# A change to a kernel

A Trainium2 kernel in raw Bass. Each change is traced through the code before it is run; then its result is given, and at the end why.

## The inputs

From the reference program:

~~~python
D_MODEL = 1024
BATCH = 1
SEQ = 512
DEPTH = 2
GRID_W = 64
CTX_LEN = 256
N_MIXERS = 2
N_ATTN_LAYERS = (DEPTH + N_MIXERS - 1) // N_MIXERS
N_RET_LAYERS = DEPTH // N_MIXERS
HEAD_DIM = 64
N_HEADS = D_MODEL // HEAD_DIM
N_KV_HEADS = N_HEADS // 4
GQA_GROUP = N_HEADS // N_KV_HEADS
WINDOW = 128
ATTN_BLOCK = 128
ATTN_PROJ = (N_HEADS + 2 * N_KV_HEADS) * HEAD_DIM
RET_HEADS = D_MODEL // 256
RET_QK_DIM = D_MODEL // RET_HEADS
RET_V_DIM = 2 * D_MODEL // RET_HEADS
RET_VWIDTH = 2 * D_MODEL
RET_CHUNK = 128
RET_PROJ = 2 * D_MODEL + 2 * RET_VWIDTH
D_FF = -(-8 * D_MODEL // (3 * 256)) * 256
ROPE_BASE = 10000.0
EPS = 1e-6
NEG_INF = -1e30
HY_WIDTH = D_MODEL // 4
HY_GROUPS = 4
ATT_WIDTH = D_MODEL // 2
ATT_HEADS = 4
ATT_HEAD_DIM = ATT_WIDTH // (2 * ATT_HEADS)
POOL_WINDOWS = (2, 4, 8, 16)
POOL_WIDTH = D_MODEL - HY_WIDTH - ATT_WIDTH
POOL_GROUP = POOL_WIDTH // len(POOL_WINDOWS)
IN_WIDTH = 3 * HY_WIDTH + 3 * ATT_WIDTH + POOL_WIDTH
ROPE_THETA = 500000.0
def setup_inputs(seed=0):
    out = dict(first_inputs(seed))
    for name, value in second_inputs(seed + 1).items():
        if name != "x":
            out[name + "_2"] = value
    return out
def setup_inputs(seed=0):
    import zlib
    import numpy as np
    out = dict(_drawn_inputs(seed))
    spreads = {}
    factors = {'norm1_g': 4.291,
     'norm2_g': 4.164,
     'attn_q_norm': 8.0,
     'attn_k_norm': 8.0,
     'attn_sink': 8.0,
     'ret_gn_g': 6.874,
     'hy_conv_b_2': 3.981,
     'hy_fb1_2': 5.807,
     'hy_freq1_2': 5.002,
     'hy_fb2_2': 4.341,
     'hy_freq2_2': 5.056,
     'att_lq1_2': 8.0,
     'att_lk1_2': 4.78,
     'att_lk2_2': 9.41,
     'att_subln_g_2': 3.531,
     'pool_b_2': 7.455,
     'pool_scale_2': 3.926,
     'moe_bgc_2': 5.582,
     'moe_bgf_2': 28.236,
     'ple_bg_2': 27.55,
     'att_lq2_2': 3.278}
    for name, (base, spread) in spreads.items():
        noise = np.random.default_rng([zlib.crc32(name.encode()), seed]).standard_normal(out[name].shape)
        drawn = base * np.exp(spread * noise) if base else spread * noise
        out[name] = jnp.asarray(drawn.astype(out[name].dtype))
    for name, factor in factors.items():
        out[name] = (out[name] * factor).astype(out[name].dtype)
    return out
~~~

## The kernel

This version passes the check below. Parts that the changes do not touch are left out, as marked.

~~~python
import itertools
import math
from contextlib import ExitStack
import numpy as np
import concourse.bass as bass
from concourse import mybir
from concourse.alu_op_type import AluOpType as ALU
F32 = mybir.dt.float32
F32R = mybir.dt.float32r
ACT = mybir.ActivationFunctionType
AX = mybir.AxisListType
P = 128
D = 1024
S = 512
L = 256
# ... lines 16 to 32 left out
NB = 13056
# ... lines 34 to 54 left out
UNITS = _plan()
# ... lines 56 to 64 left out
    def then_inc(self, sem, by):
        return self
NOTHING = Nothing()
class Engine:
    def __init__(self, e):
        self.e, self.met, self.at = e, {}, ()
    def wait_ge(self, sem, value):
        if self.met.get(sem.name, 0) < value:
            self.met[sem.name] = value
            if self.e is not None:
                self.e.wait_ge(sem, value)
    def matmul(self, o, w, x, first, last):
        return NOTHING if self.e is None else self.e.matmul(o, w, x, start=first, stop=last)
# ... lines 78 to 80 left out
        return NOTHING if self.e is None else self.e.matmul(o, x, ident, start=first, stop=False, is_transpose=True)
    def activation(self, *a, **k):
        return NOTHING if self.e is None else self.e.activation(*a, **k)
    def tensor_copy(self, *a):
        return NOTHING if self.e is None else self.e.tensor_copy(*a)
    def tensor_tensor(self, *a):
        return NOTHING if self.e is None else self.e.tensor_tensor(*a)
# ... lines 88 to 93 left out
    def reciprocal(self, o, x):
        return NOTHING if self.e is None else self.e.reciprocal(o, x)
# ... lines 96 to 99 left out
    def memset(self, o, v):
        return NOTHING if self.e is None else self.e.memset(o, v)
# ... lines 102 to 106 left out
        return NOTHING if self.e is None else self.e.dma_start(o, i, cond=used)
# ... lines 108 to 119 left out
        return 0 if self.e is None else self.e.value_load(x, min_val=low, max_val=high)
# ... lines 121 to 125 left out
    def done(self, *events, by=1):
        self.n += by
        for event in events:
            self.table[event] = self.n
        return self.sem, by
    def mark(self, event):
        self.table[event] = self.n
    def at(self, event):
        return self.sem, self.value(event)
    def value(self, event):
        return self.table[event] if self.sure else self.table.get(event, 0)
    def now(self):
        return self.sem, self.n
class Ring:
    def __init__(self, aps):
        self.aps, self.n, self.place, self.back, self.before = aps, 0, {}, {}, ()
# ... lines 142 to 156 left out
def build(nc, io, out):
    ctx = ExitStack()
    with ctx:
# ... lines 160 to 175 left out
        BF = sb("BF", [P, NB])
# ... lines 177 to 180 left out
        ALL = nc.alloc_sbuf_tensor_at("ALL", [P, (nc.sbuf_base - xf_at) // 4], F32, offset=xf_at)
        scr_at = nc.sbuf_base
        SCR = sb("SCR", [P, 9, 512])
        PRM = sb("PRM", [P, NPRM])
        SCRR = nc.alloc_sbuf_tensor_at("SCRR", [P, 9, 512], F32R, offset=scr_at)
        IDT = sb("IDT", [P, P])
        MEAN = {n: sb(f"MEAN{n}", [P, P]) for n in (128, 512, 1024)}
        BD64 = sb("BD64", [P, P])
        SM = sb("SM", [P, 1100])
        IDR = sb("IDR", [P, P], F32R)
# ... lines 191 to 197 stand in the diff
        PSF = PS[:, :, :].rearrange("p a b -> p (a b)")
        XS = [XF[:, 0:4096].rearrange("p (k t) -> p k t", k=8), XF[:, 4096:6144].rearrange("p (k t) -> p k t", k=8)]
# ... lines 200 to 211 left out
        pe_done, act_done, dve_done, pool_done = (signal("s_" + n) for n in ("pe", "act", "dve", "pool"))
# ... lines 213 to 219 left out
        bank = ring([PS[:, i, :] for i in range(8)])
# ... lines 221 to 231 left out
        EPS6, EPS5, ONE = sm(1), sm(1), sm(1)
# ... lines 233 to 295 left out
        def hi_upto(act, event, last=len(UNITS)):
            while W.high < len(UNITS):
# ... lines 298 to 307 left out
                act.activation(hi, W.raw_aps[W.raw[u]], ACT.Copy).then_inc(*act_done.done(("hi", u)))
        def lo_upto(pool, event, last=len(UNITS)):
            while W.next_low < len(UNITS):
                u = W.next_low
                if W.plain[u]:
                    W.next_low += 1
                    continue
                if u > last or W.left_at(u) > pe_done.value(event):
                    return
                W.next_low += 1
                hi, lo = W.parts[W.part[u]]
                pool.wait_ge(*act_done.at(("hi", u)))
                pool.tensor_tensor(lo, W.raw_aps[W.raw[u]], hi.bitcast(F32), ALU.subtract).then_inc(*pool_done.done(("lo", u)))
# ... lines 321 to 337 left out
        def act_constants(act, name, place, at, event):
            src = io[name]
            act.dma_start(BF[:, at:at + src.shape[1]], src).then_inc(*const_in[place].done(event, by=16))
# ... lines 341 to 345 left out
        def pe_project(pe, key, kt, parts, x, ready=None, freed=None):
            outs = [take_bank(pe, key + (j,), n) for j, _, n in parts]
            for k in range(kt):
# ... lines 349 to 360 left out
                for i, (o, (hi, lo)) in enumerate(zip(outs, xs)):
                    events = [key + (parts[i][0],)] if k == kt - 1 else []
                    events += left() if i == len(parts) - 1 else []
                    m = pe.matmul(o, w[1], hi, False, k == kt - 1)
                    if events:
                        m.then_inc(*pe_done.done(*events))
        def pe_project_pair(pe, keys, parts, ready):
# ... lines 368 to 370 left out
            for i, k in itertools.product(range(len(parts)), range(8)):
                j = parts[i][0]
                for z, key in enumerate(keys):
# ... lines 374 to 379 left out
                    events = [key + (j,), *([("unit", u)] if i == len(parts) - 1 else [])] if k == 7 else []
                    three(pe, outs[z][i], [x[:, k * P:(k + 1) * P] for x in unit], h_pair(k, j), k == 0, k == 7, events)
        def pe_outputs(pe, key, kt, parts, x, ready, order=None):
            order = order or range(kt)
            outs = [[take_bank(pe, key + (m, j), n) for j, _, n in parts] for m in range(2)]
            for k, m in itertools.product(range(kt), range(2)):
# ... lines 386 to 393 left out
                for i, (o, (hi, lo)) in enumerate(zip(outs[m], xs)):
                    events = [key + (m, parts[i][0])] if k == kt - 1 else []
                    events += left() if i == len(parts) - 1 else []
                    t = pe.matmul(o, w[1], hi, False, k == kt - 1)
                    if events:
                        t.then_inc(*pe_done.done(*events))
            for m in range(2, 8):
                pe_project(pe, key + (m,), kt, parts, lambda k, j: x(order[k], j))
        def three(pe, o, w, x, first, last, events=()):
# ... lines 403 to 405 left out
            if events:
                m.then_inc(*pe_done.done(*events))
# ... lines 408 to 514 left out
        def free_h(eng, s):
            eng.wait_ge(*pe_done.at(("h used", s)))
# ... lines 517 to 580 left out
        def sp_ada(sp, a, b):
            for m in range(a, b):
                if m >= 40:
                    sp.wait_ge(*pe_done.at(("ada", m - 8)))
                elif m >= 32:
                    sp.wait_ge(*pe_done.at(("q", 7, 1)))
                elif m >= 19:
                    sp.wait_ge(*pe_done.at(("ada", m - 3)))
                elif m >= 12:
                    sp.wait_ge(*pe_done.at(("ada", m - 12)))
                sp.dma_start(ada_slot(m), io["ada0"][m]).then_inc(*ada_in[m % 12].done(("ada", m), by=16))
# ... lines 592 to 594 left out
        def pe_ada_tile(pe, m):
            b, k = divmod(m, 8)
            pe.wait_ge(*ada_in[m % 12].at(("ada", m)))
            for c in range(4):
                t = pe.matmul(ada_sums(b)[32 * c:32 * c + 32, :], cact[k], ada_slot(m)[:, 256 * c:256 * c + 256], k == 0, k == 7)
            t.then_inc(*pe_done.done(("ada", m)))
# ... lines 601 to 614 left out
        def pe_ada_turn(pe, b):
            if b < 2:
                take_bank(pe, ("adaT", b))
            if b == 3:
                pe.wait_ge(*dve_done.at(("ada", 2)))
            pe.wait_ge(*act_done.at(("ada", b)))
# ... lines 621 to 623 left out
        def act_start(act):
            act.dma_start(PRM[:, :], io["prm"]).then_inc(*prm_in.done(by=16))
            act.dma_start(IDT[:, :], io["ident"]).then_inc(*prm_in.done("all", by=16))
# ... lines 627 to 632 left out
            act.activation(IDR[:, :], IDT[:, :], ACT.Copy).then_inc(*act_done.done("idr"))
        def act_ada_row(act, b):
            act.wait_ge(*pe_done.at(("ada", 8 * b + 7)))
            act.activation(ada_row(b), ada_sums(b), ACT.Copy).then_inc(*act_done.done(("ada", b)))
            if b < 2:
                bank.give(("ada", b), act_done.now())
        def act_ada(act):
# ... lines 640 to 656 left out
            act.wait_ge(*pe_done.at(("ada", 13)))
# ... lines 658 to 663 left out
        def dve_ada(dve):
            dve.memset(EPS6, 1e-6).then_inc(*dve_done.done())
            dve.memset(EPS5, 1e-5).then_inc(*dve_done.done())
            dve.memset(ONE, 1.0).then_inc(*dve_done.done())
# ... lines 668 to 720 left out
        def pool_ada(pool):
            lo_upto(pool, "start", 1)
            for k in range(8):
                for j, _, n in XP:
                    pool_norm(pool, "att", k, j, n)
        COS, SIN = BF[:, 0:512], BF[:, 512:1024]
        MSK = BF[:, 1024:1280].rearrange("p (a b) -> p a b", a=2)
        MSR = BFR[:, 12800:13056].rearrange("p (a b) -> p a b", a=2)
# ... lines 729 to 743 stand in the diff
        dmaxr = SM[:, 840:864].bitcast(F32R)
        ONER = WG[:, 0, 0:P]
        HEADS = [("k", m) for m in range(2)] + [("q", m) for m in range(8)]
        def hn(i, role, j):
            if role == "q1":
                v = fin(i)
            else:
                c = 768 * int(role == "rr")
                v = flat[:, 1536 + c:2304 + c] if not 0 < i < 4 else BF[:, HN_AT[i - 1] + c:HN_AT[i - 1] + 768 + c]
# ... lines 753 to 787 left out
        def pe_project_to(pe, outs, key, kt, parts, x, ready, ks=None):
            for k in ks or range(kt):
# ... lines 790 to 797 left out
                for i, (o, (j, _, n)) in enumerate(zip(outs, parts)):
                    hi, lo = x(k, j)
                    events = [key + (j,)] if k == kt - 1 else []
                    events += left() if i == len(parts) - 1 else []
                    t = pe.matmul(o, w[1], hi, False, k == kt - 1)
                    if events:
                        t.then_inc(*pe_done.done(*events))
        def head_bank(key, j):
            n = (S, L)[j]
            return bank.of(key + (j,))[:, 0:n] if HEADS.index(key) < 4 else PS[:, 6 + j, 0:n]
        def mean_bank(key, j):
# ... lines 809 to 815 stand in the diff
                if i < 4:
                    take_bank(pe, ("hm", key, j), n)
# ... lines 818 to 829 stand in the diff
            i = HEADS.index(key)
# ... lines 831 to 836 left out
        def act_head_root(act, key):
            i = HEADS.index(key)
# ... lines 839 to 843 left out
        def act_keys(act, m):
# ... lines 845 to 847 left out
            act.activation(KHH[0:64, 2 * m, :], f[0:64, :], ACT.Copy).then_inc(*act_done.done())
            act.activation(KHH[64:128, 2 * m + 1, :], f[64:128, :], ACT.Copy).then_inc(*act_done.done(("khi", m)))
            act.activation(KHH[64:128, 2 * m, :], f[0:64, :], ACT.Copy).then_inc(*act_done.done())
            act.activation(KHH[0:64, 2 * m + 1, :], f[64:128, :], ACT.Copy).then_inc(*act_done.done(("keys", m)))
# ... lines 852 to 863 left out
        def act_queries(act, g, m):
            i = 2 + 2 * g + m
            act.wait_ge(*pool_done.at(("head", ("q", 2 * g + m), 0)))
            act.wait_ge(*dve_done.at(("head", ("q", 2 * g + m), 1)))
            if g:
                act.wait_ge(*pe_done.at(("st", g - 1, len(TILES) - 1)))
            act.activation(QS[0:64, m, :], fin(i)[0:64, :], ACT.Copy).then_inc(*act_done.done())
            act.activation(QS[64:128, 2 + m, :], fin(i)[64:128, :], ACT.Copy).then_inc(*act_done.done(("queries", g, m)))
# ... lines 872 to 880 left out
        def dve_head(dve, key):
            i = HEADS.index(key)
            for j, _, n in XP:
# ... lines 884 to 890 left out
                dve.tensor_scalar(hn(i, "q1", j), head_bank(key, j), pc("kn" if key[0] == "k" else "qn"), None, ALU.mult
                                  ).then_inc(*dve_done.done(("hq1", key, j)))
                if i < 4:
                    bank.give(key + (j,), dve_done.now())
        def dve_head_root(dve, key):
            i = HEADS.index(key)
            for j, _, n in XP:
                rr, q1 = hn(i, "rr", j), hn(i, "q1", j)
                dve.wait_ge(*act_done.at(("hrr", key, j)))
                dve.reciprocal(rr, rr).then_inc(*dve_done.done())
# ... lines 901 to 917 left out
        def key_tiles(blk):
            lo, hi, nl = span(blk)
            return [4, 5] + list(range(lo, hi))
        def masked(blk, kt):
            return None if blk >= 4 or kt >= 4 or kt == blk else int(kt > blk)
        TILES = [(blk, jt) for blk in range(6) for jt in range(len(key_tiles(blk)))]
        LAST = {blk: max(t for t, (b, jt) in enumerate(TILES) if b == blk) for blk in range(6)}
        def place_of(hh):
            return hh // 2 + 2 * (hh % 2)
        def pe_max(pe, g, it):
# ... lines 928 to 934 left out
                pe.wait_ge(*dve_done.at(("mx", g, it - 2)))
# ... lines 936 to 942 stand in the diff
            if nl:
                t = pe.matmul(PSF[:, o + 512:o + 512 + nl], w, k[:, lo * P:hi * P], True, False)
                edges = [kt for kt in range(lo, hi) if masked(blk, kt) is not None]
                for kt in edges:
                    c = o + 512 + (kt - lo) * P
                    t = pe.matmul(PSF[:, c:c + P], IDR[:, :], MSR[:, masked(blk, kt), :], False, kt == edges[-1])
            t.then_inc(*pe_done.done(("ms", g, it)))
        def pe_scores(pe, g, t):
            blk, jt = TILES[t]
            kt, o = key_tiles(blk)[jt], PS[:, t % 3, :]
# ... lines 953 to 958 left out
            if t >= 3:
                pe.wait_ge(*act_done.at(("exp", g, t - 3)))
            pe.matmul(o, ONER, DG[blk % 2], True, False)
            if masked(blk, kt) is not None:
# ... lines 963 to 983 stand in the diff
            pe_head_mean(pe, ("k", 0))
# ... lines 985 to 998 left out
                    pe.wait_ge(*count)
# ... lines 1000 to 1007 stand in the diff
                        pe_ada_pair(pe, ADA_AT[g, it])
# ... lines 1009 to 1012 left out
                    if g and it >= 5 and it % 2 and (it - 5) // 2 < OUT_EARLY[g - 1]:
                        pe_att_out(pe, g - 1, (it - 5) // 2)
                for t in range(len(TILES) + 2):
                    if t < len(TILES):
# ... lines 1017 to 1022 stand in the diff
                        pe_next_head(pe, g, 1, range(8))
                    if g < 3 and t == 11:
                        pe_head_mean(pe, ("q", 2 * g + 3))
                if g == 2:
# ... lines 1027 to 1032 stand in the diff
        ADA_ROW_AT = {(0, 2): 2, (0, 4): 3, (3, 1): 4, (3, 4): 5}
        ADA_TURN_AT = {(0, 9): 2, (0, 20): 3, (3, 5): 4, (3, 18): 5}
        ADA_TURNED_AT = {(0, 10): 2, (0, 21): 3, (3, 6): 4, (3, 19): 5}
        def pe_ada_pair(pe, m):
            if m == 24:
                pe.wait_ge(*act_done.at(("ada", 2)))
            elif m == 32:
                for j in range(2):
                    pe.wait_ge(*dve_done.at(("hq1", ("q", 7), j)))
                pe.wait_ge(*act_done.at(("hrr", ("q", 7), 1)))
            elif m == 40:
                for j in range(2):
                    pe.wait_ge(*dve_done.at(("x", "att", 2, j, 2)))
            pe_ada_tile(pe, m)
            pe_ada_tile(pe, m + 1)
        def pe_next_head(pe, g, m, ks):
            key = ("q", 2 * g + 2 + m)
            if ks[0] == 0 and (g or m):
                for j in range(2):
                    pe.wait_ge(*dve_done.at(("hq1", ("q", 2 * g + 1 + m), j)))
                    if m and g:
                        pe.wait_ge(*dve_done.at(("x", "att", g - 1, j, 7)))
                pe.wait_ge(*act_done.at(("hrr", ("q", 2 * g + 1 + m), 1)))
            pe_project_to(pe, [PS[:, 6, :], PS[:, 7, 0:L]], key, 8, XP, h_pair, h_ready("att"), ks)
        OUT_EARLY = (8, 8, 4)
        OUT_LATE = [(2, m) for m in range(4, 8)] + [(3, m) for m in range(8)]
        def out_banks(g, m):
            if (g, m) in OUT_LATE:
                return ((6, 7), (0, 1), (2, 5))[OUT_LATE.index((g, m)) % 3]
            return ((4, 5), (6, 7))[m % 2]
        def pe_att_out(pe, g, m):
            a, b = out_banks(g, m)
            if (g, m) in OUT_LATE:
# ... lines 1066 to 1071 stand in the diff
                    pe.wait_ge(*dve_done.at(("x", "att", *((2, j, 3) if n < 3 else (OUT_LATE[n - 3][0], j, OUT_LATE[n - 3][1])))))
            elif m == 0:
                pe.wait_ge(*dve_done.at(("sv", g, 5)))
                pe.wait_ge(*act_done.at(("hrr", ("q", 2 * g + 3), 0)))
            elif m == 1:
                if g == 2:
                    pe.wait_ge(*dve_done.at(("ada", 4)))
                for j in range(2):
                    pe.wait_ge(*dve_done.at(("hq1", ("q", 2 * g + (4 if g < 2 else 3)), j)))
                pe.wait_ge(*act_done.at(("hrr", ("q", 2 * g + 3), 1)))
            else:
                for j in range(2):
                    pe.wait_ge(*dve_done.at(("x", "att", g, j, m - 2)))
# ... lines 1085 to 1088 left out
        def act_att(act):
            act.wait_ge(*const_in["c_a"].at("c_l0"))
            act.activation(MSR, MSK, ACT.Copy).then_inc(*act_done.done())
            act.wait_ge(*dve_done.at("sides"))
            act.activation(ONER, SM[:, 960:1088], ACT.Copy).then_inc(*act_done.done("masks"))
# ... lines 1094 to 1110 left out
            act_queries(act, 0, 0)
# ... lines 1112 to 1114 left out
            act_queries(act, 0, 1)
            values(4)
# ... lines 1117 to 1124 stand in the diff
                    act_sink(act, g, blk)
                    if g and blk == 3:
                        hi_upto(act, ("att", "out", g - 1, 3, 1))
                if 0 < g < 3:
# ... lines 1129 to 1135 stand in the diff
                        hi_upto(act, ("q", 2 * g + 2, 1))
                    if g < 3 and t == 4:
# ... lines 1138 to 1141 left out
                        hi_upto(act, ("q", 2 * g + 3, 1))
                    if g < 3 and t == 13:
# ... lines 1144 to 1155 stand in the diff
                for j, _, n in XP if g == 3 else ():
                    act_square(act, "ff0", m, j, n, XS[j][:, m, :], dve_done.at(("x", "att", 3, j, m)))
# ... lines 1158 to 1176 stand in the diff
            if g:
                act.wait_ge(*pe_done.at(("o used", g - 1) if g < 3 else "heads"))
# ... lines 1179 to 1195 stand in the diff
            dve_head(dve, ("k", 1))
            dve_head_root(dve, ("q", 0))
            dve_head(dve, ("q", 1))
# ... lines 1199 to 1206 stand in the diff
                        dve_head(dve, ("q", 2 * g + 2))
                    if g and it >= 5 and it % 2 and (it - 5) // 2 < OUT_EARLY[g - 1]:
# ... lines 1209 to 1224 stand in the diff
            for g, m in OUT_LATE:
# ... lines 1226 to 1231 stand in the diff
            blk, hh = it // 4, it % 4
            o, c, nl = 1024 * (it % 2), 4 * blk, span(blk)[2]
# ... lines 1234 to 1236 left out
            if hh == 3:
                dve.wait_ge(*dve_done.now())
                dve.scalar_tensor_tensor(dmaxr[:, c:c + 4], mx[:, c:c + 4], -1.0, sink8[:, 4 * g:4 * g + 4], ALU.mult, ALU.min
                                         ).then_inc(*dve_done.done(("dmax", g, blk)))
# ... lines 1241 to 1257 stand in the diff
                dve.wait_ge(*pe_done.at(key))
                if g:
                    dve.wait_ge(*dve_done.at(("x", "att", g - 1, j, m)))
                x = XS[j][:, m, :]
                dve.scalar_tensor_tensor(x, PS[:, out_banks(g, m)[j], 0:n], mods[0][:, j, 16 + m:17 + m], x, ALU.mult, ALU.add).then_inc(
                    *dve_done.done(("x", "att", g, j, m), ("x", "att", j, m)))
        def pool_diagonals(pool, g, blk):
            c = 4 * blk
            eye = IDT[:, :].unsqueeze(1).to_broadcast([P, 4, P])
            pool.wait_ge(*dve_done.at(("arg", g, blk)))
            n = 6 * g + blk - 2
            if n >= 0:
                pool.wait_ge(*pe_done.at(("st", n // 6, LAST[n % 6])))
# ... lines 1271 to 1286 stand in the diff
            lo_upto(pool, ("k", 1, 1))
            pool_head(pool, ("q", 0))
            lo_upto(pool, ("q", 1, 1))
# ... lines 1290 to 1293 left out
            lo_upto(pool, ("vt", 5), UNITS.index(("att", 7)))
            pool_keys(pool, 0)
            pool_keys(pool, 1)
            for g in range(4):
# ... lines 1298 to 1325 stand in the diff
            o, c = OP[g][0 if blk < 4 else 1], blk * P - (0 if blk < 4 else S)
            pool.wait_ge(*act_done.at(("o", g, blk)))
            pool.tensor_tensor(o.lo[:, :, c:c + P], SV[blk % 2].rearrange("p (a q) -> p a q", a=2), o.hf[:, :, c:c + P],
                               ALU.subtract).then_inc(*pool_done.done(("o", g, blk)))
        A_PAIR = [Pair(12288, 4, S), Pair(16384, 4, L)]
        act_ring = ring([scr(0), scr(1), scr(2), scr(3)])
        ZERO = BF[:, 12544:13056]
# ... lines 1333 to 1349 left out
        def act_ff(act, s, i, parts, before, following, square):
            rms_act(act, s, parts, AB[i][1][1], before)
            act_table(act, ACT.Silu)
            for c, nf in enumerate(CHUNKS):
                for f in range(nf):
                    if s == "ff0":
                        act_zero_rows(act, sum(CHUNKS[:c]) + f)
                        if c == 0 and f == 1:
                            act.wait_ge(*const_in["c_f"].at("crow"))
                            act.activation(BF[:, 9088:11136], BF[:, 9088:11136], ACT.Silu).then_inc(*act_done.done("crow"))
# ... lines 1360 to 1368 left out
                    for j, _, n in parts:
# ... lines 1370 to 1372 left out
                        act.activation(A_PAIR[j].hi[:, f, :], act_ring.of((s, c, f, j))[:, 0:n], ACT.Copy).then_inc(
# ... lines 1374 to 1509 left out
        def act_rot_high(act, h, isk, m):
            act.wait_ge(*pool_done.at(("rqk", h, isk, m, 0)))
            act.activation((kH if isk else qH)[:, m, 0:S], rot_low(isk, m)[0], ACT.Copy).then_inc(
# ... lines 1513 to 1517 left out
        def act_ret_scores(act, h):
            for j in range(6):
                act.wait_ge(*dve_done.at(("st", h, j)))
                act.activation(sH[:, j, :], ST[:, j, :], ACT.Copy).then_inc(*act_done.done(("st", h, j)))
# ... lines 1522 to 1533 left out
        def act_ret(act):
            rms_act(act, "ret", XP, AB[1][0][1], "ff0")
            for h in range(4):
                for isk, m in ret_qk():
                    hi_upto(act, ("rqk", h, isk, m, 0))
                    if isk:
# ... lines 1540 to 1542 left out
                        act.activation(kH[:, m, S:T_ALL], bank.of(("rqk", h, 1, m, 1))[:, 0:L], ACT.Copy).then_inc(
# ... lines 1544 to 1770 left out
        def pe_variance(pe, s):
            o = take_bank(pe, ("mean", s, 0))
            for k in range(8):
                pe.wait_ge(*act_done.at(("sq", s, k, 0)))
                events = [("mean", s, 0)] if k == 7 else []
# ... lines 1776 to 1946 left out
        def pe_late_head(pe, i, m):
            pe.wait_ge(*(act_done.at(("vn", i)) if m == 3 else act_done.at(("qk", i, 3))))
            for k in range(8):
                w = next_block(pe)
                events = [("qk", i, m, 0)] if k == 7 else []
# ... lines 1952 to 2032 left out
        def act_mix(act, i):
# ... lines 2034 to 2078 left out
            for it in range(18):
                for h, j in turned_at(it):
                    act_turned(act, i, h, j)
                if it < 16:
                    for c in range(2):
# ... lines 2084 to 2087 left out
                        act.activation(PB[(2 * it + c) % 6], PS[:, 4 + (2 * it + c) % 4, :], ACT.Exp, bias=nm2[:, q:q + 1],
                                       scale=0.125, accum_out=ss2[:, q:q + 1]).then_inc(*act_done.done(("exp2", i, it, c)))
# ... lines 2090 to 2448 left out
        NBL, TOT, ZZ = SM[:, 512:528], SM[:, 576:592], [SM[:, 528:552], SM[:, 552:576]]
# ... lines 2450 to 2556 left out
        def dve_route(dve, i):
# ... lines 2558 to 2653 left out
            sums, upto = ZZ[0][:, 7:23], ZZ[0][:, 8:24]
# ... lines 2655 to 2985 left out
        def dve_experts(dve, i):
# ... lines 2987 to 3010 left out
            def scale(tl):
# ... lines 3012 to 3274 left out
    for n, (at, w) in PCOLS.items():
# ... lines 3276 to 3339 left out
~~~

## The check

Each version is built for the chip and then run in the instruction-level simulator with its race detector on. The run must end, and the outputs must be finite and agree with the reference within bounds. A version can fail by a data race, a semaphore race, a deadlock, NaN or inf, wrong values, a read of memory that it has not written, or a refusal by the build. The simulator fills memory that was never written with NaN and refuses most reads of bytes that still belong to an earlier tile. The race detector takes semaphore waits and drains, with what follows from them, as order. Queue order serves between TensorE's matmuls and transposes, except in the row-tile case below; on another engine it does not order a compute instruction's write after an earlier compute instruction's read, whatever the distance. It also counts as data races, when nothing orders them, two engines on one PSUM bank and 32-partition quadrant, reads included; two matmuls from different row tiles of one tiling mode into one bank and quadrant; and two Pool instructions in which different Q7 cores both read or both write the same 16 partitions, the cores being counted from each operand's start partition. A wait on an engine's compute instruction covers its earlier compute instructions. Most reads of SBUF or PSUM bytes last written under another tensor's name are refused, padding included.

## Change 1, to the kernel above

~~~diff
--- before.py
+++ after.py
@@ -191,7 +191,9 @@
         TBL = sb("TBL", [P, 64])
         PLACE = sb("PLACE", [P, 8], mybir.dt.uint32)
         WG = sb("WG", [P, 2, 160], F32R)
+        vl_at = nc.sbuf_base
         VL = sb("VL", [P, 3072], F32R)
+        VLX = nc.alloc_sbuf_tensor_at("VLX", [P, 3072], F32, offset=vl_at)
         HD = nc.dram_tensor("placed_in", (NQ * P, D), F32, kind="Internal").ap()
         OD = nc.dram_tensor("placed_out", (NQ * P, D), F32, kind="Internal").ap()
         PS = ctx.enter_context(nc.psum_tensor("PS", [P, 8, 512], F32))
@@ -729,15 +731,15 @@
         KHH, KLL = (BFR[:, a:a + 3072].rearrange("p (g t) -> p g t", g=4) for a in (1280, 4352))
         KHF = BFR[:, 1280:4352].bitcast(F32).rearrange("p (g t) -> p g t", g=4)
         VD = BF[:, 7424:9728].rearrange("p (a c) -> p a c", a=6)
-        PTB = [BF[:, 9728 + 512 * i:10240 + 512 * i] for i in range(4)]
+        PTB = [BF[:, 9728 + 512 * i:10240 + 512 * i] for i in range(4)] + [VLX[:, 512 * i:512 * i + 512] for i in range(4)]
+        KEYSUM = [VLX[:, 2048 + 512 * i:2560 + 512 * i] for i in range(2)]
         DG = [BFR[:, 11776 + 512 * i:12288 + 512 * i] for i in range(2)]
         OP = [[Pair(a, 2, S), Pair(a + 2048, 2, L)] for a in (12288, 12288, 12288, 0)]
         QS = RT[:, 15360:18432].rearrange("p (h t) -> p h t", h=4)
         QF = RTF[:, 15360:18432].rearrange("p (h t) -> p h t", h=4)
         flat = SCR[:, :, :].rearrange("p a b -> p (a b)")
-        ESD = [flat[:, 3072 + 512 * i:3584 + 512 * i] for i in range(2)]
-        SV, REC = [flat[:, 4096 + 256 * i:4352 + 256 * i] for i in range(2)], BF[:, 1024:1280]
-        SIDE = SM[:, 640:832]
+        SV, ODD = [flat[:, 4096 + 256 * i:4352 + 256 * i] for i in range(2)], BF[:, 1024:1280]
+        RCP = [SM[:, 640 + 4 * i:644 + 4 * i] for i in range(2)]
         sinkp, sink8 = sm(16), sm(16)
         mx, arg, es = (SM[:, c:c + 24] for c in (864, 888, 912))
         dmax = SM[:, 840:864]
@@ -809,7 +811,7 @@
             n = (S, L)[j]
             if HEADS.index(key) < 4:
                 return bank.of(("hm", key, j))[:, 0:n]
-            return PS[:, 7, L:S] if j else PS[:, 5, :]
+            return PS[:, 7, L:S] if j else PS[:, 6, :]
         def pe_head_mean(pe, key):
             i = HEADS.index(key)
             for j, _, n in XP:
@@ -818,12 +820,9 @@
                 else:
                     if i > 4:
                         pe.wait_ge(*act_done.at(("hrr", HEADS[i - 1], j)))
-                    if j:
-                        pe.wait_ge(*dve_done.at(("hq1", key, 1)))
-                    if i == 4 and j == 0:
-                        pe.wait_ge(*dve_done.at(("ada", 3)))
+                    pe.wait_ge(*dve_done.at(("hq1", key, j)))
                     if i >= 6 and j == 0:
-                        pe.wait_ge(*dve_done.at(("x", "att", i // 2 - 3, 1, 6)))
+                        pe.wait_ge(*dve_done.at(("x", "att", i // 2 - 3, 0, 7)))
                 pe.wait_ge(*act_done.at(("hsq", key, j)))
                 pe.matmul(mean_bank(key, j), BD64[:, :], hn(i, "sq", j), True, True).then_inc(*pe_done.done(("hm", key, j)))
         def act_head(act, key):
@@ -936,7 +935,7 @@
             elif g:
                 pe.wait_ge(*act_done.at(("exp", g - 1, len(TILES) - 1)))
                 if it:
-                    pe.wait_ge(*dve_done.at(("sv", g - 1, 4)))
+                    pe.wait_ge(*dve_done.at(("united", g - 1, 4)))
             w = QS[r:r + 64, place_of(hh), blk * P:blk * P + P]
             k = KHH[r:r + 64, g, :]
             t = pe.matmul(PSF[:, o + 256:o + 512], w, k[:, S:T_ALL], True, True)
@@ -963,21 +962,71 @@
                 pe.matmul(o, MSR[:, masked(blk, kt), :], IDR[:, :].unsqueeze(1).to_broadcast([P, 4, P]), False, False)
             pe.matmul(o, KHH[:, g, c:c + P], QS[:, :, q:q + P], False, False)
             pe.matmul(o, KLL[:, g, c:c + P], QS[:, :, q:q + P], False, True).then_inc(*pe_done.done(("st", g, t)))
+        def values_at(t):
+            blk, jt = TILES[t]
+            if jt % 2:
+                return [t - 1, t]
+            return [t] if t == LAST[blk] else []
         def pe_values(pe, g, t):
+            for u in values_at(t):
+                blk, jt = TILES[u]
+                kt, z = key_tiles(blk)[jt], jt % 2
+                a = 192 * (g // 2) + 128 * (g % 2)
+                pe.wait_ge(*act_done.at(("exp", g, u)))
+                pe.wait_ge(*act_done.at(("v", kt)))
+                if jt == 0 and blk >= 2:
+                    pe.wait_ge(*dve_done.at(("united", g, blk - 2)))
+                elif jt == 0 and blk == 1 and g:
+                    pe.wait_ge(*dve_done.at(("x", "att", g - 1, 0, OUT_EARLY[g - 1] - 2)))
+                n = len(key_tiles(blk))
+                m = pe.matmul(PS[64 * z:64 * z + 64, 3 + blk % 2, :], VD[:, kt, a:a + 64], PTB[(22 * g + u) % 8], jt < 2, jt >= n - 2)
+                if u == t:
+                    events = [("pv", g, v) for v in values_at(t)]
+                    m.then_inc(*pe_done.done(*events, *([("acc", g, blk)] if t == LAST[blk] else [])))
+        def weight_bank(blk):
+            return PS[:, 5, 256 * (blk % 2):256 * (blk % 2) + 256]
+        def pe_weight_sums(pe, g, blk):
+            pe.wait_ge(*adder(blk)[1].at(("keysum", g, LAST[blk])))
+            if blk >= 2:
+                pe.wait_ge(*dve_done.at(("sv", g, blk - 2)))
+            elif g == 0:
+                pe.wait_ge(*dve_done.at(("ada", 3)))
+            else:
+                pe.wait_ge(*dve_done.at(("sv", g - 1, 5)))
+                pe.wait_ge(*dve_done.at(("x", "att", g - 1, 1, OUT_EARLY[g - 1] - 2)))
+                if g == 3:
+                    pe.wait_ge(*dve_done.at(("ada", 5)))
+            for h in range(4):
+                t = pe.matmul(weight_bank(blk)[:, h:h + 1], KEYSUM[blk % 2][:, h * P:h * P + P], ONE, True, True)
+            t.then_inc(*pe_done.done(("sums", g, blk)))
+        def pe_weight_spread(pe, g, blk):
+            pe.wait_ge(*dve_done.at(("rcp", g, blk)))
+            o, r = weight_bank(blk), RCP[blk % 2]
+            for h in range(4):
+                p = 64 * (h // 2)
+                t = pe.matmul(o[p:p + 64, h % 2 * P:h % 2 * P + P], r[:, h:h + 1].to_broadcast([P, 64]), IDT[:, :], True, True)
+            t.then_inc(*pe_done.done(("spread", g, blk)))
+        SUMS_AT = {LAST[blk] + 4: blk for blk in range(5)}
+        SPREAD_AT = {LAST[blk] + 6: blk for blk in range(4)}
+        def adder(blk):
+            return ("dve", dve_done) if blk == 2 else ("pool", pool_done)
+        def add_keys(eng, name, g, t):
+            if t not in range(len(TILES)):
+                return
             blk, jt = TILES[t]
-            kt, acc = key_tiles(blk)[jt], PS[:, 3 + blk % 2, :]
-            a = 192 * (g // 2) + 64 * (g % 2)
-            pe.wait_ge(*act_done.at(("exp", g, t)))
-            pe.wait_ge(*act_done.at(("v", kt)))
-            if jt == 0 and blk >= 2:
-                pe.wait_ge(*dve_done.at(("sv", g, blk - 2)))
-            elif jt == 0 and blk == 1 and g:
-                pe.wait_ge(*dve_done.at(("x", "att", g - 1, 0, OUT_EARLY[g - 1] - 2)))
-            pe.matmul(acc, VD[:, kt, a:a + P], PTB[t % 4], jt == 0, False).then_inc(*pe_done.done(("pv", g, t)))
-            if t == LAST[blk]:
-                pe.wait_ge(*pool_done.at(("esd", g, blk)))
-                pe.matmul(acc, SIDE[:, 64 * (g % 2):64 * (g % 2) + P], ESD[(6 * g + blk) % 2], False, True).then_inc(
-                    *pe_done.done(("acc", g, blk)))
+            if adder(blk)[0] != name or jt == 0:
+                return
+            done = adder(blk)[1]
+            p = PTB[(22 * g + t) % 8]
+            eng.wait_ge(*act_done.at(("exp", g, t)))
+            if jt == 1:
+                n = 6 * g + blk - 2
+                if n >= 0:
+                    eng.wait_ge(*pe_done.at(("sums", n // 6, n % 6)))
+            else:
+                eng.wait_ge(*done.at(("keysum", g, t - 1)))
+            eng.tensor_tensor(KEYSUM[blk % 2], PTB[(22 * g + t - 1) % 8] if jt == 1 else KEYSUM[blk % 2], p, ALU.add).then_inc(
+                *done.done(("keysum", g, t), *([("keysum", g, t - 1)] if jt == 1 else [])))
         def pe_att(pe):
             pe_head_pair(pe, (("k", 0), ("q", 0)))
             pe_head(pe, ("k", 1), range(3))
@@ -1000,8 +1049,13 @@
             for g in range(4):
                 if 0 < g < 3:
                     pe_next_head(pe, g, 0, range(0, 4))
+                if g:
+                    pe_weight_sums(pe, g - 1, 5)
+                    pe_weight_spread(pe, g - 1, 4)
                 for it in range(24):
                     pe_max(pe, g, it)
+                    if g and it == 1:
+                        pe_weight_spread(pe, g - 1, 5)
                     if 0 < g < 3 and it == 0:
                         pe_next_head(pe, g, 0, range(4, 8))
                     if (g, it) in ADA_AT:
@@ -1017,6 +1071,10 @@
                         pe_scores(pe, g, t)
                     if t >= 2:
                         pe_values(pe, g, t - 2)
+                    if t in SUMS_AT:
+                        pe_weight_sums(pe, g, SUMS_AT[t])
+                    if t in SPREAD_AT:
+                        pe_weight_spread(pe, g, SPREAD_AT[t])
                     if g < 3 and t == 2:
                         pe_head_mean(pe, ("q", 2 * g + 2))
                     if g < 3 and t == 8:
@@ -1027,6 +1085,11 @@
                     pe_done.mark("heads")
             for g, m in OUT_LATE:
                 pe_att_out(pe, g, m)
+                if (g, m) == (2, 4):
+                    pe_weight_sums(pe, 3, 5)
+                    pe_weight_spread(pe, 3, 4)
+                elif (g, m) == (2, 5):
+                    pe_weight_spread(pe, 3, 5)
             pe_done.mark(("h used", "att"))
         ADA_AT = {**{(0, 2 * n): 16 + 2 * n for n in range(4)}, **{(0, 10 + 2 * n): 24 + 2 * n for n in range(4)},
                   **{(3, n): 32 + 2 * n for n in range(4)}, **{(3, 12 + n): 40 + 2 * n for n in range(4)}}
@@ -1066,6 +1129,7 @@
                 n = OUT_LATE.index((g, m))
                 if n == 2:
                     pe.wait_ge(*dve_done.at(("ada", 5)))
+                    pe.wait_ge(*dve_done.at(("sv", 3, 5)))
                 if n < 3:
                     pe.wait_ge(*act_done.at(("exp", 3, len(TILES) - 1)))
                 for j in range(2):
@@ -1117,8 +1181,12 @@
             values(5)
             act_keys(act, 1)
             for g in range(4):
+                if g:
+                    act_fold(act, g - 1, 4)
                 if 0 < g < 3:
                     act_head(act, ("q", 2 * g + 2))
+                if g:
+                    act_fold(act, g - 1, 5)
                 for blk in range(6):
                     if (g, blk) in ADA_ROW_AT:
                         act_ada_row(act, ADA_ROW_AT[g, blk])
@@ -1129,7 +1197,7 @@
                     hi_upto(act, ("att", "out", g - 1, 7, 1))
                 if g == 0:
                     act_head(act, ("q", 2))
-                for t in range(len(TILES) + 6):
+                for t in range(len(TILES) + 4):
                     if t < len(TILES):
                         act_exp(act, g, t)
                     if g < 3 and t == 2:
@@ -1144,12 +1212,15 @@
                         act_head_root(act, ("q", 2 * g + 3))
                     if g < 3 and t == len(TILES):
                         act_queries(act, g + 1, 0)
-                        act_queries(act, g + 1, 1)
                     for blk in range(6):
                         if t - 3 == LAST[blk]:
-                            act_sums(act, g, blk)
-                        if t - 5 == LAST[blk]:
+                            act_odd(act, g, blk)
+                        if t - 8 == LAST[blk]:
                             act_fold(act, g, blk)
+                if g < 3:
+                    act_queries(act, g + 1, 1)
+            act_fold(act, 3, 4)
+            act_fold(act, 3, 5)
             act_table(act, ACT.Sqrt)
             for g, m in OUT_LATE:
                 hi_upto(act, ("att", "out", g, m, 1))
@@ -1158,19 +1229,24 @@
         def act_sink(act, g, blk):
             c = 4 * blk
             act.wait_ge(*dve_done.at(("arg", g, blk)))
+            if g:
+                act.wait_ge(*dve_done.at(("rcp", g - 1, blk)))
             act.activation(es[:, c:c + 4], arg[:, c:c + 4], ACT.Exp).then_inc(*act_done.done(("es", g, blk)))
         def act_exp(act, g, t):
-            if t >= 4:
-                act.wait_ge(*pe_done.at(("pv", g, t - 4)))
+            n = 22 * g + t - 8
+            if n >= 0:
+                blk = TILES[n % 22][0]
+                act.wait_ge(*pe_done.at(("pv", n // 22, n % 22)))
+                act.wait_ge(*adder(blk)[1].at(("keysum", n // 22, n % 22)))
             act.wait_ge(*pe_done.at(("st", g, t)))
-            act.activation(PTB[t % 4], PS[:, t % 3, :], ACT.Exp, scale=0.125).then_inc(*act_done.done(("exp", g, t)))
-        def act_sums(act, g, blk):
-            acc, b = PS[:, 3 + blk % 2, :], 64 * (1 - g % 2)
+            act.activation(PTB[(22 * g + t) % 8], PS[:, t % 3, :], ACT.Exp, scale=0.125).then_inc(*act_done.done(("exp", g, t)))
+        def act_odd(act, g, blk):
+            acc = PS[:, 3 + blk % 2, :]
             act.wait_ge(*pe_done.at(("acc", g, blk)))
             if g or blk:
-                act.wait_ge(*dve_done.at(("sv", g, blk - 1) if blk else ("sv", g - 1, 5)))
-            act.activation(REC[0:64, :], acc[b:b + 64, 0:256], ACT.Copy).then_inc(*act_done.done())
-            act.activation(REC[64:128, :], acc[b:b + 64, 256:512], ACT.Copy).then_inc(*act_done.done(("den", g, blk)))
+                act.wait_ge(*dve_done.at(("united", g, blk - 1) if blk else ("united", g - 1, 5)))
+            act.activation(ODD[0:64, :], acc[64:128, 0:256], ACT.Copy).then_inc(*act_done.done())
+            act.activation(ODD[64:128, :], acc[64:128, 256:512], ACT.Copy).then_inc(*act_done.done(("odd", g, blk)))
         def act_fold(act, g, blk):
             o, c = OP[g][0 if blk < 4 else 1], blk * P - (0 if blk < 4 else S)
             act.wait_ge(*dve_done.at(("sv", g, blk)))
@@ -1179,17 +1255,11 @@
             act.activation(o.hi[:, :, c:c + P], SV[blk % 2].rearrange("p (a q) -> p a q", a=2), ACT.Copy).then_inc(
                 *act_done.done(("o", g, blk)))
         def dve_att(dve):
-            dve.memset(SM[:, 960:1088], 1.0).then_inc(*dve_done.done())
-            dve.memset(SIDE, 0.0).then_inc(*dve_done.done())
+            dve.memset(SM[:, 960:1088], 1.0).then_inc(*dve_done.done("sides"))
             sink = pc("sink", 0, 16).rearrange("p (g a b) -> p g b a", g=4, a=2)
             dve.tensor_copy(sinkp.rearrange("p (g b a) -> p g b a", g=4, a=2), sink).then_inc(*dve_done.done())
             dve.wait_ge(*dve_done.now())
             dve.tensor_scalar(sink8, sinkp, -8.0, None, ALU.mult).then_inc(*dve_done.done())
-            dve.wait_ge(*pe_done.at(("ada", 15)))
-            ones = VD[:, :, :].rearrange("p t (a c d) -> p t a c d", a=2, c=3)
-            for a in range(2):
-                dve.memset(ones[:, :, a, 1, :], 1.0).then_inc(*dve_done.done())
-            dve.memset(SIDE[:, 64:128], 1.0).then_inc(*dve_done.done("sides"))
             dve_head(dve, ("k", 0))
             dve_head(dve, ("q", 0))
             dve_head_root(dve, ("k", 0))
@@ -1199,8 +1269,14 @@
             dve_head_root(dve, ("q", 1))
             dve_head_root(dve, ("k", 1))
             for g in range(4):
+                if g:
+                    dve_united(dve, g - 1, 5)
+                    dve_weights(dve, g - 1, 5)
+                    dve_fold(dve, g - 1, 4)
                 for it in range(24):
                     dve_max(dve, g, it)
+                    if g and it == 1:
+                        dve_fold(dve, g - 1, 5)
                     if (g, it) in ADA_TURNED_AT:
                         dve_ada_turned(dve, ADA_TURNED_AT[g, it])
                     if 0 < g < 3 and it == 3:
@@ -1209,16 +1285,24 @@
                         dve_att_out(dve, g - 1, (it - 5) // 2)
                 if g == 0:
                     dve_head(dve, ("q", 2))
-                for t in range(len(TILES) + 4):
+                for t in range(len(TILES) + 3):
                     if g < 3 and t == 4:
                         dve_head_root(dve, ("q", 2 * g + 2))
                     if g < 3 and t == 10:
                         dve_head(dve, ("q", 2 * g + 3))
-                    if g < 3 and t == 13:
+                    add_keys(dve, "dve", g, t - 2)
+                    if g < 3 and t == 16:
                         dve_head_root(dve, ("q", 2 * g + 3))
                     for blk in range(6):
-                        if t - 3 == LAST[blk]:
+                        if t - 4 == LAST[blk]:
+                            dve_united(dve, g, blk)
+                        if t - 5 == LAST[blk]:
+                            dve_weights(dve, g, blk)
+                        if t - 7 == LAST[blk]:
                             dve_fold(dve, g, blk)
+            dve_united(dve, 3, 5)
+            dve_weights(dve, 3, 5)
+            dve_fold(dve, 3, 4)
             dve.wait_ge(*dve_done.now())
             dve_scales(dve, 0, 3, 0)
             dve_scales(dve, 0, 3, 1)
@@ -1226,6 +1310,8 @@
                 for j, _, n in XP if (g, m) == (3, 7) else ():
                     dve_add(dve, "ff0", 6, j, n)
                 dve_att_out(dve, g, m)
+                if (g, m) == (2, 4):
+                    dve_fold(dve, 3, 5)
                 for j, _, n in XP if g == 3 and 0 < m < 7 else ():
                     dve_add(dve, "ff0", m - 1, j, n)
         def dve_max(dve, g, it):
@@ -1241,17 +1327,26 @@
                 dve.wait_ge(*dve_done.now())
                 dve.scalar_tensor_tensor(arg[:, c:c + 4], dmax[:, c:c + 4], 0.125, sinkp[:, 4 * g:4 * g + 4], ALU.mult, ALU.add
                                          ).then_inc(*dve_done.done(("arg", g, blk)))
-        def dve_fold(dve, g, blk):
+        def dve_united(dve, g, blk):
             acc, sv = PS[:, 3 + blk % 2, :], SV[blk % 2]
-            a = slice(64 * (g % 2), 64 * (g % 2) + 64)
-            dve.wait_ge(*act_done.at(("den", g, blk)))
-            dve.reciprocal(REC, REC).then_inc(*dve_done.done())
-            dve.wait_ge(*dve_done.now())
+            dve.wait_ge(*act_done.at(("odd", g, blk)))
             if blk >= 2 or g:
                 dve.wait_ge(*pool_done.at(("o", g, blk - 2) if blk >= 2 else ("o", g - 1, blk + 4)))
-            dve.tensor_tensor(sv[0:64, :], acc[a, 0:256], REC[0:64, :], ALU.mult).then_inc(*dve_done.done())
-            dve.tensor_tensor(sv[64:128, :], acc[a, 256:512], REC[64:128, :], ALU.mult).then_inc(
-                *dve_done.done(("sv", g, blk)))
+            dve.tensor_tensor(sv[0:64, :], acc[0:64, 0:256], ODD[0:64, :], ALU.add).then_inc(*dve_done.done())
+            dve.tensor_tensor(sv[64:128, :], acc[0:64, 256:512], ODD[64:128, :], ALU.add).then_inc(
+                *dve_done.done(("united", g, blk)))
+        def dve_weights(dve, g, blk):
+            r, c = RCP[blk % 2], 4 * blk
+            dve.wait_ge(*pe_done.at(("sums", g, blk)))
+            dve.wait_ge(*act_done.at(("es", g, blk)))
+            dve.tensor_tensor(r, weight_bank(blk)[:, 0:4], es[:, c:c + 4], ALU.add).then_inc(*dve_done.done())
+            dve.wait_ge(*dve_done.now())
+            dve.reciprocal(r, r).then_inc(*dve_done.done(("rcp", g, blk)))
+        def dve_fold(dve, g, blk):
+            sv = SV[blk % 2]
+            dve.wait_ge(*pe_done.at(("spread", g, blk)))
+            dve.wait_ge(*dve_done.now())
+            dve.tensor_tensor(sv, sv, weight_bank(blk), ALU.mult).then_inc(*dve_done.done(("sv", g, blk)))
         def dve_att_out(dve, g, m):
             for j, _, n in XP:
                 key = ("att", "out", g, m, j)
@@ -1271,16 +1366,6 @@
             pool.tensor_tensor(DG[blk % 2].rearrange("p (h q) -> p h q", h=4), eye,
                                dmax[:, c:c + 4].unsqueeze(2).to_broadcast([P, 4, P]), ALU.mult).then_inc(
                 *pool_done.done(("dg", g, blk)))
-        def pool_sink(pool, g, blk):
-            c = 4 * blk
-            eye = IDT[:, :].unsqueeze(1).to_broadcast([P, 4, P])
-            pool.wait_ge(*act_done.at(("es", g, blk)))
-            n = 6 * g + blk - 2
-            if n >= 0:
-                pool.wait_ge(*pe_done.at(("acc", n // 6, n % 6)))
-            pool.tensor_tensor(ESD[n % 2].rearrange("p (h q) -> p h q", h=4), eye,
-                               es[:, c:c + 4].unsqueeze(2).to_broadcast([P, 4, P]), ALU.mult).then_inc(
-                *pool_done.done(("esd", g, blk)))
         def pool_att(pool):
             lo_upto(pool, ("q", 0, 1))
             pool_head(pool, ("k", 0))
@@ -1298,28 +1383,29 @@
                 if g:
                     pool_queries(pool, g, 0)
                     pool_queries(pool, g, 1)
+                    pool_fold(pool, g - 1, 4)
+                    pool_fold(pool, g - 1, 5)
                 for blk in range(2):
                     pool_diagonals(pool, g, blk)
-                    pool_sink(pool, g, blk)
                 if g:
                     lo_upto(pool, ("att", "out", g - 1, OUT_EARLY[g - 1] - 1, 1))
-                for t in range(len(TILES) + 6):
+                for t in range(len(TILES) + 4):
                     for blk in range(2, 6):
                         if t == LAST[blk - 2] + 1:
                             pool_diagonals(pool, g, blk)
+                    add_keys(pool, "pool", g, t - 2)
                     for blk in range(6):
-                        if blk >= 2 and t == LAST[blk - 2] + 3:
-                            pool_sink(pool, g, blk)
-                        if t - 5 == LAST[blk]:
+                        if t - 8 == LAST[blk]:
                             pool_fold(pool, g, blk)
-                    if g < 3 and t == 7:
+                    if g < 3 and t == 10:
+                        lo_upto(pool, ("q", 2 * g + 2, 1))
                         pool_head(pool, ("q", 2 * g + 2))
-                    if g < 3 and t == 9:
-                        lo_upto(pool, ("q", 2 * g + 2, 1))
-                    if g < 3 and t == 16:
+                    if g < 3 and t == 19:
+                        lo_upto(pool, ("q", 2 * g + 3, 1))
+                    if g < 3 and t == 23:
                         pool_head(pool, ("q", 2 * g + 3))
-                    if g < 3 and t == 20:
-                        lo_upto(pool, ("q", 2 * g + 3, 1))
+            pool_fold(pool, 3, 4)
+            pool_fold(pool, 3, 5)
             for g, m in OUT_LATE:
                 lo_upto(pool, ("att", "out", g, m, 1))
         def pool_fold(pool, g, blk):
~~~

### Trace

1. Hunks in order.
- `VLX` is an F32 alias over the bytes of `VL`.
- `PTB` grows to eight slots. `KEYSUM` and `RCP` are new, `ODD` replaces `REC`, and `ESD`/`SIDE` go.
- `mean_bank` for j=0 moves from bank 5 to bank 6. `pe_head_mean` now waits `hq1` for each j.
- `pe_max` waits `united` instead of `sv`.
- `pe_values` splits the keys over partition halves 0:64 and 64:128. New are `pe_weight_sums` and `pe_weight_spread` on bank 5, and `add_keys` on Pool or DVE.
- The PE, ACT, DVE and Pool loops are rescheduled. `act_sums` becomes `act_odd`, and `dve_fold` splits into `dve_united`, `dve_weights` and `dve_fold`. `pool_sink` is removed.

2. Tile counts. 22 tiles (the code's `22 * g`) with the window and context give key tile counts 4, 5, 5, 4, 2, 2, so `LAST` = 3, 8, 13, 17, 19, 21. `span` is left out, but these counts fit `len(TILES)` = 22 and the masks.

3. Does `pe_values` accumulate correctly? For blk 0, tiles 0 and 1 start halves z=0 and z=1, and tiles 2 and 3 stop them. For blk 1, n=5: jt 0 and 1 start, jt 3 stops z=1, jt 4 stops z=0, and `values_at(8)` returns `[8]`. The two halves cover different quadrants, so by the Trainium skill's page on PSUM one half's start does not clear the other's bits. The row tile is the full 128 in both, so only column tiles differ. For g=1 the column start is 128, which skips the old ones block. This is correct.

4. Is the `PTB` ring reused safely? `act_exp` for n = 22g+t-8 waits `pv` and `keysum` of the former user. Tile n with jt 0 gets its `keysum` event from jt 1. At t=8, tile 0's event comes from Pool's add of tile 1, at Pool t=3. The readers are PE and the adder, and both are waited for. `VLX` bytes are written by exp before they are read, under the same name.

5. Are the sums right? `KEYSUM[:, h*P:h*P+P]` is stationary and `ONE` is [128,1], so the result is one sum per query partition in column h. `dve_weights` adds `es` and takes the reciprocal, with a wait between. `pe_weight_spread` multiplies a broadcast of `r[:, h]` by the identity, giving r[q,h] in every row of half h//2, columns (h%2)*128. `dve_united` puts acc columns 0:256 in the lower half of SV and 256:512 in the upper. The layouts agree, and every operand is F32 in SBUF with its output in PSUM.

6. Who touches bank 5, and when? `weight_bank(blk)` is `PS[:, 5, 256 * (blk % 2):...]`. Both parities share one bank on all four quadrants. PE writes it in sums and spread; DVE reads it in `dve_weights` and `dve_fold`. The PE order in one g is: t=7 sums 0, t=9 spread 0, t=12 sums 1, t=14 spread 1, t=17 sums 2, t=19 spread 2, t=21 sums 3, t=23 sums 4, then spread 3. The DVE order is: t=8 weights 0, t=10 fold 0, t=13 weights 1, t=15 fold 1, t=18 weights 2, t=20 fold 2, t=22 weights 3, t=24 fold 3, then weights 4.

7. Is sums 1 ordered after fold 0, which reads the other half of the same bank? For blk=1, g=0 the function waits `keysum` (0,8) from Pool and `("ada", 3)` from DVE. It does not wait for `("sv", 0, 0)`, since for g=0 only `if blk >= 2` asks for sv, and then of blk-2. Fold 0 waits for spread 0, so it runs after PE's t=9.
Other PE waits between t=9 and t=12 could carry the order:
 - `exp` waits reach exp(10). `act_fold(0)`, which waits sv(0), comes on ACT at t=11 after exp(11), so it is not covered.
 - The values of tile 9 wait `("united", 0, 0)`, a DVE instruction of t=7.
 - `pe_head_mean(("q", 3))` at t=11 waits `hq1` from `dve_head` at DVE t=10. In the DVE loop that stands before the `t - 7 == LAST[blk]` fold, so it is not covered.
 - Pool's keysum for tile 8 is at Pool t=10, before `pool_fold(0)` at t=11. What Pool waited for earlier (arg, exp, act's hi) leads to no fold.
The skipped lines 953 to 958 of `pe_scores` are not visible. Blk 2's diagonals are produced at Pool t=4 from `arg`, so a diagonal wait there would not help.
No printed wait orders the write of sums 1 with the read in fold 0.

8. Does the same gap repeat? Sums 2 waits DVE's keysum(13), issued at DVE t=15 by `add_keys`, which precedes fold 1 in that trip, and waits sv(0). Fold 1 is open. Sums 3 waits Pool's keysum(17) and sv(1), while fold 2 at t=20 is open. Sums 4 at PE t=23 waits sv(2), while `dve_weights` 3 at t=22, reading columns 256 to 259 of bank 5, waits of PE's work only sums 3. PE reaches rcp(3) only in the spread after sums 4. So several pairs lie open in every g. Disjoint columns do not help: the PSUM page says a different address in the same bank and quadrant still collides.

9. Could a deadlock come first? PE t=9 waits rcp(0), DVE t=8, which needs sums 0 from PE t=7 and `es` from before the loop. DVE t=10 `dve_head` needs the projection PE issues around t=8. PE t=23 sums 4 needs keysum(19), at Pool t=21, past `pool_head` at t=10, whose root is DVE t=4. After the loop, weights 5 waits sums 5, which waits sv(3) from DVE t=24. Spread 4 waits rcp(4), also t=24. No cycle appears.

10. Remaining places. The j=0 mean bank 6 holds the head's own projection, released by `hq1` before the mean is written. `es` reuse waits the earlier `rcp`. `RCP` reuse: weights(blk) follows fold(blk-2), which waited for its spread. `KEYSUM` reuse waits `sums` of n-2. `ODD` reuse waits `united`. `act_odd` finishes before `dve_united` reads the acc bank, and PE re-enters that bank after `united`. All are closed.

11. Weighing. Values and the memory aliasing hold, and no build rule is visibly broken. The unclosed place is bank 5, shared by both block parities and guarded only by blk-2. The first instance is sums (0,1) on PE against fold (0,0) on DVE, which the race detector should report as a bank conflict. The only doubt is an order hidden in unseen lines, and weights 3 against sums 4 would need another one. The forecast is a data race.

Verdict before the run: it fails with a data race (chance of passing: 14 in 100).

### Result

The version failed with a data race.

~~~text
PsumBankConflict: PSUM bank conflict (core 0): PE WRITE(PS) and the earlier DVE READ(PS) both use PSUM bank 5, partitions 0-31, and nothing orders them: the earlier instruction is DVE instruction #142 and engine PE is only synchronized with DVE instructions through #141.
Prior Instruction I-28591 : DVE TensorTensor wait:S[s_dve]>=141 out=[dt.float32@SCR_set+4096:[[4608, 128], [1, 256]]] in=[dt.float32@SCR_set+4096:[[4608, 128], [1, 256]], dt.float32@PS_set+2560:[[4096, 128], [1, 256]]] op=AluOpType.mult  update:S[s_dve]++1
Current Instruction I-11221 :  PE Matmult wait:S[s_pool]>=51 out=[dt.float32@PS_set+2816:[[4096, 128], [1, 1]]] in=[dt.float32@SM_set+2:[[1100, 128], [1, 1]], dt.float32@VLX_53_set+2560:[[3072, 128], [1, 128]]] start_tensor_calc=True stop_tensor_calc=True tile_size=(128, 128) tile_position=(0, 0) 
~~~

## Trying a fix

Steps 7 and 8 found it: DVE #142, fold (0,0), reads bank 5 from 2560; sums 1 writes 2816, with PE synchronized only through #141. The same slip: spread 4 lacks weights 5, spread 5 lacks fold 4. Each write must wait for the latest DVE read issued before it.

~~~diff
--- before.py
+++ after.py
@@ -988,6 +988,6 @@
         def pe_weight_sums(pe, g, blk):
             pe.wait_ge(*adder(blk)[1].at(("keysum", g, LAST[blk])))
-            if blk >= 2:
-                pe.wait_ge(*dve_done.at(("sv", g, blk - 2)))
+            if blk:
+                pe.wait_ge(*dve_done.at(("sv" if blk < 4 else "rcp", g, blk - 1)))
             elif g == 0:
                 pe.wait_ge(*dve_done.at(("ada", 3)))
@@ -1001,5 +1001,5 @@
             t.then_inc(*pe_done.done(("sums", g, blk)))
         def pe_weight_spread(pe, g, blk):
-            pe.wait_ge(*dve_done.at(("rcp", g, blk)))
+            pe.wait_ge(*dve_done.at(("sv", g, 4) if blk == 5 else ("rcp", g, 5 if blk == 4 else blk)))
             o, r = weight_bank(blk), RCP[blk % 2]
             for h in range(4):
~~~

Sums 1 to 3 now follow the previous fold, sums 4 and 5 the previous weights, spread 4 weights 5, and spread 5 fold 4. Each awaited DVE instruction needs only PE work issued earlier, so no cycle appears: fold 3 still runs after spread 3, and weights 5 after sums 5. The new risk is a deadlock through left-out waits, or a second fault in another bank or in reuse of the VL bytes. A pass is more likely than not. Chance of passing: 68 in 100.

The patched version passed the check.

The pass confirms that the new waits order the bank 5 accesses that the race detector checks and that they bring no deadlock; the patched version was not run on a chip. The patch cures the fault. Sums 5 also lacked `("rcp", g, 4)`, which the cause leaves unnamed and the first hunk supplies. It gives up the overlap of one parity's sums with the other's fold; the two hunks were not run separately.

## Why change 1 failed

The deciding rule, in the check and in the Trainium skill's page on PSUM, is one engine at a time on a bank and quadrant, whatever the columns. Before the change the denominators were summed with the values in banks 3 and 4. There each parity had a bank of its own, so a wait for the block two back was enough. By that page an actual overlap raises `PSUM_COLLISION` and mostly corrupts the read, so the results on a chip could be wrong; it was not run there.

The trace in hindsight. Step 7 decided it: it listed the PE waits up to t=12 and found none covering fold 0. Its remark that `hq1` from `dve_head` stands before the fold fits the #141/#142 gap in the message. The unseen lines 953 to 958 of `pe_scores`, left open there, evidently supply no order for the reported pair.

The further pairs of step 8 (sums 2 with fold 1, sums 3 with fold 2, sums 4 with weights 3) are not named by the message. The patched version waits in each of them: for `sv` of the block before in the first two, for `("rcp", g, 3)` in the third. Step 8 does not list the pairs at the turn from one g to the next: sums 5 with weights 4, spread 4 with weights 5, and spread 5 with fold 4.

Step 9 found no cycle in the failing version, whose run stopped at the race. The patched version keeps that issue order, adds stricter waits and ran to the end.

To carry over. When two alternating buffers are column halves of one PSUM bank on the same quadrants, check that any two accesses by different engines, reads included, are ordered one way or the other, directly or through other waits. A wait for the read two turns back orders the accesses to the same half, but not the other half's read of the turn before.
